# A change to a kernel

A Trainium2 kernel in raw Bass. Each change is traced through the code before it is run; then its result is given, and at the end why.

## The inputs

From the reference program:

~~~python
D_MODEL = 1024
BATCH = 1
SEQ = 256
DEPTH = 2
HEAD_DIM = 64
POOL_WIDTH = D_MODEL // 4
POOL_WINDOWS = (2, 4, 8, 16)
N_POOL_GROUPS = len(POOL_WINDOWS)
POOL_GROUP_DIM = POOL_WIDTH // N_POOL_GROUPS
CONV_WIDTH = (3 * D_MODEL) // 8
CONV_KERNEL = 31
SGU_WIDTH = D_MODEL - POOL_WIDTH - CONV_WIDTH
SGU_HEADS = SGU_WIDTH // HEAD_DIM
CHUNK = 128
D_MIX = POOL_WIDTH + CONV_WIDTH + SGU_WIDTH
D_IN = POOL_WIDTH + 2 * CONV_WIDTH + 2 * SGU_WIDTH
D_FF = ((8 * D_MODEL // 3 + 127) // 128) * 128
N_EXPERTS = 8
TOP_K = 2
D_FF_EXPERT = 7 * D_MODEL // 2
N_MOD = 6
EPS = 1e-6
CTX_LEN = 256
GRID_W = 64
HG_WIDTH = D_MODEL // 2
HG_DIM = 128
HG_HEADS = HG_WIDTH // HG_DIM
CHUNK_2 = 64
DA_WIDTH = D_MODEL // 4
DA_HEADS = 4
DA_V = DA_WIDTH // DA_HEADS
DA_QK = DA_V // 2
DA_QK_WIDTH = DA_HEADS * 2 * DA_QK
Q_BLOCK = 128
ROPE_THETA = 10000.0
ROPE_AXIS_DIM = DA_QK // 2
FT_WIDTH = D_MODEL // 4
FT_GROUPS = 4
MIX_WIDTH = HG_WIDTH + DA_WIDTH + FT_WIDTH
def setup_inputs(seed=0):
    out = dict(first_inputs(seed))
    for name, value in second_inputs(seed + 1).items():
        if name != "x":
            out[name + "_2"] = value
    return out
def setup_inputs(seed=0):
    import zlib
    import numpy as np
    out = dict(_drawn_inputs(seed))
    spreads = {}
    factors = {'conv_b': 5.903,
     'conv_ln_b': 4.011,
     'router_b': 4.011,
     'norm_g_2': 3.037,
     'hg_lb_logits_2': 8.0,
     'hg_onorm_2': 8.0,
     'da_subln_2': 8.0}
    for name, (base, spread) in spreads.items():
        noise = np.random.default_rng([zlib.crc32(name.encode()), seed]).standard_normal(out[name].shape)
        drawn = base * np.exp(spread * noise) if base else spread * noise
        out[name] = __import__('jax').numpy.asarray(drawn.astype(out[name].dtype))
    for name, factor in factors.items():
        out[name] = (out[name] * factor).astype(out[name].dtype)
    return out
~~~

## The kernel

This version passes the check below. Parts that the changes do not touch are left out, as marked.

~~~python
import math
from contextlib import ExitStack
import numpy as np
import concourse.bass as bass
from concourse import mybir
ALU = mybir.AluOpType
ACT = mybir.ActivationFunctionType
F32 = mybir.dt.float32
U8 = mybir.dt.uint8
I32 = mybir.dt.int32
AX_X = mybir.AxisListType.X
P = 128
D = 1024
KC = D // P
SEQ = 256
# ... lines 16 to 30 left out
HG = 512
HEADS = 4
LEVELS = 7
STRIP = 32
STRIP_LEVEL = 2
# ... lines 36 to 38 left out
class Count:
    def __init__(self):
        self.n, self.k, self.per, self.it = {}, {}, {}, None
    def up(self, sem, by=1):
        s = id(sem)
        if self.it is None:
            self.n[s] = self.n.get(s, 0) + by
            return self.n[s]
        assert s in self.per, sem
        self.k[s] = self.k.get(s, 0) + by
        return self.it * self.per[s] + (self.n.get(s, 0) + self.k[s])
    def at(self, sem):
        s = id(sem)
        now = self.n.get(s, 0) + self.k.get(s, 0)
        return now if self.it is None else self.it * self.per[s] + now
    def begin(self, it, *per):
        self.it, self.per, self.k = it, {id(s): n for s, n in per}, {}
    def end(self, passes):
        for s, n in self.per.items():
            assert self.k.get(s, 0) == n, (self.k.get(s, 0), n)
            self.n[s] = self.n.get(s, 0) + n * passes
        self.it, self.per, self.k = None, {}, {}
# ... lines 61 to 86 left out
LAST_READ = {}
for _r in range(ROUNDS):
    for _k in range(KC):
        for _q, (_bh, _, _, _) in enumerate(strips_of(_r)):
            LAST_READ[gu_slot(_bh, _k)] = (_r, _k, _q)
LAST_READ = {at: n for n, at in LAST_READ.items()}
def shape_constants():
# ... lines 94 to 97 left out
    masks = np.zeros((P, 2, LEVELS - STRIP_LEVEL, STRIP), np.uint8)
    for lv in range(STRIP_LEVEL, LEVELS):
# ... lines 100 to 103 left out
        masks[:, 0, lv - STRIP_LEVEL] = np.take_along_axis(forward, same_strip, 1)
        masks[:, 1, lv - STRIP_LEVEL] = np.take_along_axis(backward, same_strip, 1)
    eye = np.take_along_axis(ident, same_strip, 1)
    band = np.zeros((SEQ, 4, SEQ), np.float32)
    for g, w in enumerate(POOL_WINDOWS):
# ... lines 109 to 137 left out
def program(nc, a, out, stages):
    ctx = ExitStack()
    with ctx:
        def sb(name, shape, dt=F32):
            return ctx.enter_context(nc.sbuf_tensor("sb_" + name, shape, dt))
        def sem(name):
            return ctx.enter_context(nc.semaphore(name))
# ... lines 145 to 154 left out
        mask_words = sb("mask_words", [P, 2 * (LEVELS - STRIP_LEVEL) * STRIP // 4], I32)
        masks = mask_words[:, :].bitcast(U8).rearrange("p (d l t) -> p d l t", d=2, l=LEVELS - STRIP_LEVEL)
# ... lines 157 to 168 left out
        free_marks = sb("free_marks", [1, 16])
# ... lines 170 to 233 left out
        kd_tok = view(0, 2, HG)
        block_prod = view(1024, 2, HG)
        scores = view(2048, 2, 2, HG)
        f_tok = view(4096, 4, 2, HG)
        qT_of = {2: view(8192, HEADS, 4 * P), 3: view(8192, HEADS, TX * P)}
        v_tok = view(10240, 4, HG)
        dvft = view(12288, 4, 512)
        g_tok = view(14336, 4, HG)
        xn_flat = xn[:, :, :].rearrange("p s n -> p (s n)")
        gate_flat = gate_bc[:, :, :].rearrange("p s n -> p (s n)")
        o_tok = part(hT_flat, 0, 4, HG)
        q_dec = part(hT_flat, 2048, 2, 2, HG)
        state = part(mix_flat, 1024, 2, HEADS, P)
        dqk = part(mix_flat, 0, 4, 512)
        bounds = view(14336, 2, 2, HG)
        bound_tmp = view(11264, 2, HG)
        one_less_bound = view(9216, 2, HG)
        dqkT = part(xn_flat, 0, 4, 512)
        f_T = part(xn_flat, 0, 2, HG)
        o_square = part(xn_flat, 1024, 2, HG)
# ... lines 254 to 257 left out
        k_dec = part(gate_flat, 0, 2, 2, HG)
# ... lines 259 to 313 left out
        silu_done = sem("silu_done")
        hb_done = sem("hb_done")
# ... lines 316 to 377 left out
        SGU_BANK = (4, 5, 2)
        LOGIT, TOP, EQ1, CUM, SEL1, EQ2, SEL2, SEL, DIFF, EXPD, W1, W2, COMB, POS = range(14)
        loaded = {}
        final_gain = gate_bc[:, 1, :]
        params2_in = sem("params2_in")
        bounds_exp_in = sem("bounds_exp_in")
        bounds_exp = sem("bounds_exp")
        lam_in = sem("lam_in")
        lam_exp = sem("lam_exp")
        in_copied = sem("in_copied")
        forget_ready = sem("forget_ready")
        roped = sem("roped")
        dqk_turned = sem("dqk_turned")
        dqkT_ready = sem("dqkT_ready")
        attn_scores = sem("attn_scores")
        attn_max = sem("attn_max")
        attn_exp = sem("attn_exp")
        attn_w = sem("attn_w")
        attn_wT = sem("attn_wT")
        attn_wT_sb = sem("attn_wT_sb")
        attn_o = sem("attn_o")
        attn_o_sb = sem("attn_o_sb")
        head_ss = sem("head_ss")
        out_normed = sem("out_normed")
        out_turned = sem("out_turned")
        out_copied = sem("out_copied")
        gates_turned = [sem(f"gates_turned{d}") for d in range(2)]
        gates_T = [sem(f"gates_T{d}") for d in range(2)]
        gates_used = [sem(f"gates_used{d}") for d in range(2)]
# ... lines 407 to 412 stand in the diff
        state_ps = [sem(f"state_ps{d}") for d in range(2)]
        state_done = [sem(f"state_done{d}") for d in range(2)]
        scan_o = [sem(f"scan_o{d}") for d in range(2)]
        o_added = [sem(f"o_added{d}") for d in range(2)]
        SCAN = [(2, 3), (3, 2), (0, 1), (1, 0)]
        LAST = 3
        FIRST = {2: 0, 3: 1, 0: 0, 1: 1}
        MX, NMX, DEN, RDEN, LAM, HS = 24, 26, 28, 30, 32, 36
        def out_bank(L, n, t):
            return (4, 0, 2, 6)[t] + n if L >= 2 and T_OUT[L] == 4 else (4, 6)[t] + n if L >= 2 else (2, 6)[t] + n
        def down_bank(T, n, t):
            return ((4, 5, 0, 1), (2, 3, 4, 5))[n][t] if T == 4 else 2 + 2 * n + t
        def o_bank(d):
            return psum[:, d, :]
        def turn_bank(d):
# ... lines 428 to 433 stand in the diff
            return sum(2 * T_OUT[m] for m in stages if m < L) + (TX if L >= 2 else 0)
        block = ctx.enter_context(nc.Block())
        ada = [a["ada_w"][l].rearrange("(p k) n -> p k n", k=KC) for l in range(2)] + \
              [a["w_mod_2"][l].rearrange("(p k) n -> p k n", k=KC) for l in range(2)]
        w_in1 = [a["w_in"][l].rearrange("(k p) n -> p k n", p=P) for l in range(2)]
        w_out1 = [a["w_out"][l].rearrange("(k p) n -> p k n", p=P) for l in range(2)]
        w_in2 = [a["w_in_2"][l].rearrange("(k p) n -> p k n", p=P) for l in range(2)]
        w_out2 = [a["w_out_2"][l].rearrange("(k p) n -> p k n", p=P) for l in range(2)]
        ffn_gate = a["ffn_w_gate"][0].rearrange("(k p) n -> p k n", p=P)
        ffn_up = a["ffn_w_up"][0].rearrange("(k p) n -> p k n", p=P)
        ffn_down = a["ffn_w_down"][0].rearrange("(k p) n -> p k n", p=P)
        ffn2_in = [a["w_ffn_in_2"][l].rearrange("(k p) n -> p k n", p=P) for l in range(2)]
        ffn2_down = [a["w_ffn_out_2"][l].rearrange("(k p) n -> p k n", p=P) for l in range(2)]
        moe_gate = a["moe_w_gate"][0].rearrange("e (k p) n -> e p k n", p=P)
        moe_up = a["moe_w_up"][0].rearrange("e (k p) n -> e p k n", p=P)
        moe_down = a["moe_w_down"][0].rearrange("e (k p) n -> e p k n", p=P)
        C1_COLS = [(256, 384), (640, 384), (0, 256), (1408, 384), (1024, 384)]
        C2_COLS = [2560, 3072, 1536, 2048, 512, 0, 1024]
        DOWN = [(n, kb) for n in range(2) for kb in range(3)]
        T_IN = [2, 2, 4, 4]
        T_OUT = [2, 2, 4, 2]
        slot_k1024 = [w.rearrange("p k n -> p (k n)").rearrange("p (k n) -> p k n", n=D)
                      for w in [r[:, :, :] for r in ring] + moe_ring[SLOTS:]]
        slot_k2048 = [r[:, :, :].rearrange("p k n -> p (k n)").rearrange("p (k n) -> p k n", n=2048) for r in ring]
        slot_gu = [w.rearrange("p k (h n) -> p k h n", h=2) for w in slot_k1024]
        @block.sync
        def _(sp):
            c = Count()
            L = 0
            def const(dst, src, sem=late_in):
                sp.dma_start(dst, src).then_inc(sem, 16)
                loaded[id(sem)] = loaded.get(id(sem), 0) + 16
            def claim(j, it=0, step=0):
                frd = freed_of(L)[j]
                sp.wait_ge(frd, it + (c.at(frd) + step + 1))
# ... lines 469 to 488 left out
            def ffn(gate, up, down):
# ... lines 490 to 497 left out
                for s, (n, kb) in enumerate(DOWN):
                    plain(down[:, kb * 8:min(kb * 8 + 8, FFC), n * 512:(n + 1) * 512])
                    mods(with_down[s])
            def moe(batch):
                def expert(e):
                    for s in range(21):
# ... lines 504 to 507 left out
                        if s < 14:
                            u, half = divmod(s, 2)
                            for h, w in enumerate((moe_gate, moe_up)):
# ... lines 511 to 531 left out
            for n, name in enumerate(("c", "c_2", "c_ctx_2")):
# ... lines 533 to 547 left out
            def late_consts():
# ... lines 549 to 551 left out
                for l in range(2):
                    for n, name in enumerate(("sgu_ln_g", "sgu_ln_b")):
                        const(sgu_ln[:, 2 * l + n, :], a[name][l:l + 1, :].to_broadcast((P, SGU_W)))
# ... lines 555 to 559 left out
                const(final_gain, a["final_norm_g"].rearrange("(o n) -> o n", o=1).to_broadcast((P, D)))
# ... lines 561 to 565 left out
            for L in stages:
                if L < 2:
                    for s, (lo, w) in enumerate(C1_COLS):
# ... lines 569 to 575 left out
                else:
                    l = L - 2
                    for j, lo in enumerate(C2_COLS[:SLOTS]):
# ... lines 579 to 582 left out
                    for dst, src in ((dft_tok, a["k_dft_tok"].rearrange("(t p) n -> p t n", p=P)),
                                     (dft_ch, a["k_dft_ch"]),
                                     (onorm, a["hg_onorm_2"][l:l + 1, :].to_broadcast((P, P))),
                                     (subln, a["da_subln_2"][l:l + 1, :].to_broadcast((P, 64))),
                                     (lam4, a["da_lambda_2"][l:l + 1].rearrange("o n d -> o (n d)").to_broadcast((P, P)))):
                        sp.dma_start(dst, src).then_inc(params2_in, 16)
                    if l:
                        src = a["hg_lb_logits_2"].rearrange("(o d) l n -> o (d l n)", o=1).to_broadcast((P, 4 * HG))
# ... lines 591 to 610 left out
        def banks(lo, n=1):
# ... lines 612 to 615 left out
        def _(pe):
            c = Count()
# ... lines 618 to 625 left out
            def transpose(dst, src, n=P):
                return pe.transpose(dst, src, ident[0:n, 0:n])
# ... lines 628 to 705 left out
            def mixer1(L):
# ... lines 707 to 731 left out
                for n in range(TX * CC):
                    t, j = n // CC, n % CC
                    dst = psum[:, SGU_BANK[n // 2], (n % 2) * SEQ:(n % 2 + 1) * SEQ]
                    pe.matmul(dst, v_n[:, t, j * P:(j + 1) * P],
                              sgu_wT[:, 2 * j:2 * j + 2, :].rearrange("p h q -> p (h q)"), start=True, stop=False)
                    lo = (L * SGU_HEADS + 2 * j) * P
                    mm = pe.matmul(dst, ones[0:1, :], sgu_bias[0:1, lo:lo + 2 * P], start=False, stop=True)
# ... lines 739 to 750 left out
            def out_proj(L):
                j = [take(L), take(L)]
                for t in range(T_OUT[L]):
                    for n in range(2):
# ... lines 755 to 764 left out
                        if t == T_OUT[L] - 1:
                            owed.append(freed_of(L)[j[n]])
                tile_in()
            def mixer2(L):
                W = T_OUT[L]
                units = [(t, h) for t in range(W) for h in range(HEADS)]
# ... lines 771 to 793 left out
                def values(u):
# ... lines 795 to 799 left out
                    for n, kt in enumerate(kts):
# ... lines 801 to 810 left out
                def tile(j, t, turned=None):
                    dst = tile_bank()
                    for k in range(KC):
                        mm = pe.matmul(dst, hT[:, k, t * P:(t + 1) * P], ring[j][:, k, :],
# ... lines 815 to 822 left out
                def fourier(half, n):
                    dst = tile_bank()
                    s, lo = n // 2, 256 + (n % 2) * P
                    for t in range(TX):
                        if half:
                            mm = pe.matmul(dst[:, 0:SEQ], dft_ch[:, t, :], fu[:, t * SEQ:(t + 1) * SEQ],
                                           start=(t == 0), stop=(t == TX - 1))
                        else:
                            mm = pe.matmul(dst, dvft[:, 2 * s + t, lo:lo + P], dft_tok[:, t, :],
# ... lines 832 to 834 left out
                for n, (b, t) in enumerate(FIRST_TILES[L]):
# ... lines 836 to 864 left out
                for h in range(HEADS):
                    dst = tile_bank()[:, 0:W * P]
                    for k in range(KC):
                        mm = pe.matmul(dst, ring[j][:, k, h * P:(h + 1) * P], hT[:, k, 0:W * P],
# ... lines 869 to 875 left out
                for t in range(W):
# ... lines 877 to 883 left out
                for t in range(W):
# ... lines 885 to 891 left out
                def turn_gates(n):
                    for d, t in enumerate(SCAN[n]):
                        if n:
                            pe.wait_ge(gates_T[d], c.up(gates_T[d]))
                        if n >= 2:
                            pe.wait_ge(state_done[d], c.up(state_done[d]))
                        for h in range(HEADS):
                            tr = transpose(turn_bank(d)[:, h * P:(h + 1) * P], f_tok[:, t, d, h * P:(h + 1) * P])
                        tr.then_inc(gates_turned[d], 1)
                def near(d, dst, k, q):
                    for h in range(HEADS):
                        for b in range(4):
                            at = slice(h * P + STRIP * b, h * P + STRIP * (b + 1))
                            mm = pe.matmul(dst[STRIP * b:STRIP * (b + 1), h * STRIP:(h + 1) * STRIP], k[:, at], q(at),
                                           start=True, stop=True)
                    return mm
                def level(n, d, lv):
                    t = SCAN[n][d]
                    dst, k, q = level_bank(d, lv), k_dec[:, n % 2, d, :], q_dec[:, n % 2, d, :]
                    pe.wait_ge(level_qk[d], c.up(level_qk[d]))
                    if lv == LEVELS - 1:
                        if n and SCAN[n - 1][d] < W:
                            pe.wait_ge(far_scores[d], c.up(far_scores[d], 3))
                        near(d, dst[:, HEADS * STRIP:], k, lambda at: qT[:, at.start // P, t * P + at.start % P:t * P + at.start % P + STRIP])
                    if lv >= STRIP_LEVEL:
                        mm = near(d, dst, k, lambda at: q[:, at])
                    else:
                        m = P >> (lv + 1)
                        for h in range(HEADS):
                            for b in range(1 << lv):
                                key = 2 * m * b + m * d
                                query = 2 * m * b + m * (1 - d)
                                mm = pe.matmul(dst[key:key + m, h * m:(h + 1) * m], k[:, h * P + key:h * P + key + m],
                                               q[:, h * P + query:h * P + query + m], start=True, stop=True)
                    mm.then_inc(level_ps[d], 1)
                def turn_keys(n, d, decayed):
                    pe.wait_ge(gates_T[d], c.at(gates_T[d]) + 1)
                    pe.wait_ge(level_qk[d], decayed)
                    for h in range(HEADS):
                        tr = transpose(turn_bank(d)[:, h * P:(h + 1) * P], k_dec[:, n % 2, d, h * P:(h + 1) * P])
                    tr.then_inc(kd_turned[d], 1)
                def new_state(n, d):
                    t = SCAN[n][d]
                    pe.wait_ge(kd_ready[d], c.up(kd_ready[d]))
                    for h in range(HEADS):
                        mm = pe.matmul(turn_bank(d)[:, h * P:(h + 1) * P], kd_tok[:, d, h * P:(h + 1) * P],
                                       v_tok[:, t, h * P:(h + 1) * P], start=True, stop=True)
                    mm.then_inc(state_ps[d], 1)
                def outputs(n, d):
                    t = SCAN[n][d]
                    if n == LAST:
# ... lines 943 to 949 stand in the diff
                        at = slice(h * P, (h + 1) * P)
                        if n:
                            pe.matmul(o_bank(d)[:, at], q_dec[:, n % 2, d, at], state[:, d, h, :], start=True, stop=False)
                        mm = pe.matmul(o_bank(d)[:, at], scores[:, n % 2, d, at], v_tok[:, t, at], start=(n == 0), stop=True)
                    mm.then_inc(scan_o[d], 1)
                if L == 3:
                    pe.wait_ge(forget_ready, c.up(forget_ready, 8))
                turn_gates(0)
                for n, step in enumerate(SCAN):
                    decayed = [c.up(sem) if n else 0 for sem in level_qk]
                    for lv in reversed(range(LEVELS)):
                        for d in range(2):
                            if step[d] < W:
                                level(n, d, lv)
                        for d in range(2):
                            if n and lv == 6:
                                turn_keys(n - 1, d, decayed[d])
                            if n and lv == 5:
                                new_state(n - 1, d)
                            if n and lv == 4 - d:
                                if SCAN[n - 1][d] < W:
                                    outputs(n - 1, d)
                                else:
                                    c.up(level_put[d], LEVELS - 1)
                        if n < LAST and lv == 1:
                            turn_gates(n + 1)
                for d in range(2):
                    c.up(gates_T[d])
                    outputs(LAST, d)
                for s in range(W // 2):
# ... lines 980 to 982 left out
                for t in range(W):
# ... lines 984 to 986 left out
                    for h in range(HEADS):
# ... lines 988 to 990 left out
                pe.wait_ge(gate_ready, c.up(gate_ready, W // 2))
            def ffn(L, T):
# ... lines 993 to 1006 left out
                for n, (b, t) in enumerate(cover_tiles(T)):
# ... lines 1008 to 1022 left out
                for b in range(len(js), 11):
                    j = take(L)
                    for cc in range(2):
# ... lines 1026 to 1031 left out
                        for half, dst in enumerate(ff_banks(u, T)):
                            lo = half * GU + cc * P
                            for k in range(KC):
                                mm = pe.matmul(dst, ring[j][:, k, lo:lo + P], hT[:, k, 0:T * P],
# ... lines 1036 to 1041 left out
                        if n == 0:
                            pe.wait_ge(hb_done, hidden + 4)
                            for at, (first, t) in enumerate(cover_tiles(T)):
# ... lines 1045 to 1061 left out
                gated = T_OUT[L]
                for s, (n, kb) in enumerate(DOWN):
# ... lines 1064 to 1124 left out
            def scatter(done=scattered):
                if done is scattered:
# ... lines 1127 to 1130 left out
                for t in range(TX):
# ... lines 1132 to 1136 left out
                    mm.then_inc(done, 1)
            def moe(batch):
# ... lines 1139 to 1141 left out
                def expert(first=False, last=False):
# ... lines 1143 to 1147 left out
                    def gate_up(r):
                        for k in range(KC):
                            for q, (bh, g, lo, w) in enumerate(strips_of(r)):
# ... lines 1151 to 1156 left out
                                if (r, k, q) in LAST_READ:
                                    done = freed[LAST_READ[r, k, q] % 7]
                                    if (k, q) == (KC - 1, 3):
                                        owed.append(done)
                                    else:
                                        mm.then_inc(done, 1)
# ... lines 1163 to 1229 left out
            for n, (height, lo) in enumerate(PACKS):
# ... lines 1231 to 1242 left out
            for L in stages:
# ... lines 1244 to 1266 left out
                else:
                    ffn(L, T_OUT[L])
# ... lines 1269 to 1276 left out
        def _(act):
            c = Count()
# ... lines 1279 to 1296 left out
            def square(src, junk, at, done=ss_ready):
                act.activation(junk, src, ACT.Square, accum_out=st[:, at:at + 1]).then_inc(done, 1)
                act.wait_ge(done, c.up(done))
# ... lines 1300 to 1306 left out
            def y_square(done, t, n, bank):
                act.wait_ge(done, c.up(done))
# ... lines 1309 to 1322 left out
            def out_norm(L):
                for t in range(T_OUT[L]):
# ... lines 1325 to 1378 left out
            def mixer2(L):
                W = T_OUT[L]
                units = W * HEADS
                def copied(dst, f):
                    act.wait_ge(proj, c.up(proj))
                    act.activation(dst, psum[:, tiles[0] % 2, 0:dst.shape[1]], f).then_inc(in_copied, 1)
                    tiles[0] += 1
                def attention(u):
                    if 0 <= u - 1 < units:
                        act.wait_ge(attn_wT, c.up(attn_wT))
                        n = 4 if (u - 1) // HEADS < TX else 2
                        act.activation(wT[:, (u - 1) % 2, 0:n, :].rearrange("p k q -> p (k q)"),
                                       psum[:, 6, 0:n * P], ACT.Copy).then_inc(attn_wT_sb, 1)
                    if u < units:
                        act.wait_ge(attn_max, c.up(attn_max))
                        N = 512 if u // HEADS < TX else SEQ
# ... lines 1395 to 1399 left out
                    if 2 <= u < units + 2 and (u - 2) % HEADS == HEADS - 1:
                        act.wait_ge(attn_o, c.up(attn_o, HEADS))
                        act.activation(od_tok[:, (u - 2) // HEADS, :], psum[:, 7, 0:256], ACT.Copy).then_inc(attn_o_sb, 1)
                tiles = [0]
                for n, (b, t) in enumerate(FIRST_TILES[L]):
# ... lines 1405 to 1420 left out
                        attention(n)
                        if fourier_step(L, n):
                            half, f = fourier_step(L, n)
                            copied(mixT[:, 6 + f % 2, (f // 2) * SEQ:(f // 2 + 1) * SEQ] if half else fu, ACT.Copy)
                for t in range(4):
                    copied(v_tok[:, t, :], ACT.Copy)
                    attention(8 + t)
                for h in range(HEADS):
                    copied(qT_of[L][:, h, :], ACT.Silu)
                    attention(12 + h)
                attention(16)
                for t in range(W):
                    copied(g_tok[:, t, :], ACT.Silu)
                    if t == 0:
                        attention(17)
                def heads_out(n, width, lo):
                    act.wait_ge(head_ss, c.up(head_ss))
                    act.activation(st[:, HS:HS + 4 * W], st[:, HS:HS + 4 * W], ACT.Sqrt, bias=eps[:, :], scale=1.0 / width)\
                        .then_inc(root_ready, 1)
                    for t in range(W):
                        act.wait_ge(out_turned, c.up(out_turned))
                        act.activation(mixT[:, lo:lo + n, t * P:(t + 1) * P],
                                       psum[:, 4 + t % 2, 0:n * P].rearrange("p (c t) -> p c t", c=n), ACT.Copy)\
                            .then_inc(out_copied, 1)
                heads_out(2, 64, 4)
                heads = lambda ap: ap.rearrange("p (h n) -> p h n", h=HEADS)
                def gates(n):
                    for d in range(2):
# ... lines 1449 to 1454 stand in the diff
                gates(0)
                for n, step in enumerate(SCAN):
                    if n:
                        for d in range(2):
                            act.wait_ge(kd_turned[d], c.up(kd_turned[d]))
                            act.activation(kd_tok[:, d, :], turn_bank(d), ACT.Copy).then_inc(kd_ready[d], 1)
                    for d in range(2):
                        if step[d] < W:
                            act.wait_ge(level_put[d], c.up(level_put[d], LEVELS - STRIP_LEVEL))
                            for b in range(4):
                                r = slice(STRIP * b, STRIP * (b + 1))
# ... lines 1466 to 1472 stand in the diff
                        if n < LAST and lv == 0:
                            gates(n + 1)
                        for d in range(2):
                            if step[d] < W:
                                act.wait_ge(level_ps[d], c.up(level_ps[d], LEVELS - 1 if lv else 1))
                                m = P >> (lv + 1)
                                for b in range(1 << lv):
                                    key, query = 2 * m * b + m * d, 2 * m * b + m * (1 - d)
                                    ins = act.activation(
                                        heads(scores[key:key + m, n % 2, d, :])[:, :, query:query + m],
                                        level_bank(d, lv)[key:key + m, 0:HEADS * m].rearrange("p (h n) -> p h n", h=HEADS),
                                        ACT.Copy)
                                ins.then_inc(far_scores[d], 1)
                for d in range(2):
                    c.up(gates_used[d])
                for s in range(W // 2):
                    copy_gate(s, (6, 2)[s])
                heads_out(4, P, 0)
                out_norm(L)
            def ffn(L, T):
                ffT, sg = ff_space(T)
                sg_tok, _ = cover_space(T)
                with_gu, with_down = mods_of_ffn(L)
                for n in range(4):
                    if n == cover_turn(T):
                        norm_copy(L, 1, T - 1, 4)
                    act.wait_ge(gu_done, c.up(gu_done))
                    act.activation(sg_tok[:, n, :], psum[:, n, 0:GU], ACT.Silu).then_inc(silu_done, 1)
# ... lines 1501 to 1586 left out
            for L in stages:
# ... lines 1588 to 1608 left out
                else:
                    ffn(L, T_OUT[L])
        @block.vector
        def _(dve):
            c = Count()
# ... lines 1614 to 1620 left out
            def mods_to_columns(M, groups, bank):
                for g in groups:
# ... lines 1623 to 1625 left out
                    ins = TT(at(modcol[:, M % 2, 16 * g:16 * (g + 1), :]),
                             psum[:, bank, lo:lo + 48].rearrange("p (q b s) -> p q b s", q=4, b=4),
                             at(bias.to_broadcast((P, 16, 3))), ALU.add)
# ... lines 1629 to 1653 left out
            def diagonal(dst, L, i, s):
                g = gcol[:, L % 2, i, s, :].rearrange("p (k o) -> p k o", o=1)
                TT(dst, ident[:, :].rearrange("p (o f) -> p o f", o=1).to_broadcast((P, KC, P)),
                   g.to_broadcast((P, KC, P)), ALU.mult).then_inc(diag_ready, 1)
# ... lines 1658 to 1660 left out
            def norm(t, dst=None):
                inverse(RS + t)
                TS(xn[:, t % 2, :] if dst is None else dst, x[:, t, :], st[:, RS + t:RS + t + 1], None, ALU.mult)\
# ... lines 1664 to 1671 left out
            def gated_add(done, t, n, bank):
                dve.wait_ge(done, c.up(done))
# ... lines 1674 to 1681 left out
            def gate_half(done, t, n, bank):
# ... lines 1683 to 1693 left out
            def out_norm(L):
                dve.wait_ge(gate_ready, c.up(gate_ready, max(T_OUT[L] // 2, 1)))
                for t in range(T_OUT[L]):
                    step = gated_add if L < 2 else gate_half
                    step(w_out_done, t, 0, out_bank(L, 0, t))
                    if t:
                        norm_copy(L, 1, t - 1, 4)
                    step(w_out_done, t, 1, out_bank(L, 1, t))
# ... lines 1702 to 1704 left out
            def mixer1(L):
# ... lines 1706 to 1753 left out
                def rows_of(i):
                    return lnw[:, i, :].rearrange("p (o t) -> p o t", o=1).to_broadcast((P, CC, SEQ))
# ... lines 1756 to 1769 left out
            def mixer2(L):
                W = T_OUT[L]
# ... lines 1772 to 1774 left out
                for t in range(TX):
# ... lines 1776 to 1778 left out
                    cos = X(rope[:, t, 0, :]).to_broadcast((P, 16, 32))
                    TT(r1.rearrange("p (g n) -> p g n", g=16), dqk[:, t, :].rearrange("p (g n) -> p g n", g=16), cos, ALU.mult)
                    for h in range(2):
                        sin = rope[:, t, 1, :].rearrange("p (o a h j) -> p o a h j", o=1, a=2, h=2)[:, :, :, h, :]\
                            .to_broadcast((P, 16, 2, 8))
# ... lines 1784 to 1801 left out
                pairs = lam4.rearrange("p (a b d) -> p a b d", a=2, b=2)
                tmp = rope_tmp[:, 0, 0:64].rearrange("p (a d) -> p a d", a=2)
                link(TT(tmp, pairs[:, :, 0, :], pairs[:, :, 1, :], ALU.mult))
# ... lines 1805 to 1814 left out
                def attention_max(u):
                    N = 512 if u // HEADS < TX else SEQ
# ... lines 1817 to 1820 left out
                def attention_weights(u):
                    N = 512 if u // HEADS < TX else SEQ
# ... lines 1823 to 1828 left out
                units = W * HEADS
# ... lines 1830 to 1837 left out
                        if fourier_step(L, n):
                            c.up(in_copied)
                    if n < units:
                        attention_weights(n)
                c.up(in_copied, 8 + W)
                def head_norm(tok, width, gain, times):
                    n = HEADS * width
                    four = lambda ap: ap.rearrange("p (h n) -> p h n", h=HEADS)
                    for t in range(W):
                        tmp = (o_square if times is not None else od_square)[:, t % 2, 0:n]
                        link(TT(tmp, tok[:, t, :], tok[:, t, :], ALU.mult))
                        ins = dve.reduce_sum(st[:, HS + 4 * t:HS + 4 * t + 4], four(tmp), AX_X)
                    ins.then_inc(head_ss, 1)
                    dve.wait_ge(root_ready, c.up(root_ready))
                    link(dve.reciprocal(st[:, HS:HS + 4 * W], st[:, HS:HS + 4 * W]))
                    for t in range(W):
                        r = st[:, HS + 4 * t:HS + 4 * t + 4].rearrange("p (h o) -> p h o", o=1).to_broadcast((P, HEADS, width))
                        o = four(tok[:, t, :])
                        link(TT(o, o, r, ALU.mult))
                        ins = TT(o, o, X(gain).to_broadcast((P, HEADS, width)), ALU.mult)
                        if times is not None:
                            link(ins)
                            ins = TT(tok[:, t, :], tok[:, t, :], times[:, t, :], ALU.mult)
                        ins.then_inc(out_normed, 1)
                dve.wait_ge(attn_o_sb, c.up(attn_o_sb, W))
                head_norm(od_tok, 64, subln, None)
                for s in range(W // 2):
                    diagonal(diag_mix[:, s, :, :], L, 0, s)
                dve.wait_ge(in_copied, c.at(in_copied))
# ... lines 1867 to 1886 stand in the diff
                    want = SCAN[n][d] < W
# ... lines 1888 to 1925 stand in the diff
                        if n:
                            ins = STT(state[:, d, h, :], state[:, d, h, :], whole(n, d)[:, h:h + 1], new, ALU.mult, ALU.add)
                        else:
                            ins = dve.tensor_copy(state[:, d, h, :], new)
                    ins.then_inc(state_done[d], 1)
                def add_outputs(n, d):
                    t = SCAN[n][d]
                    dve.wait_ge(scan_o[d], c.up(scan_o[d]))
                    if n in (0, 2):
                        ins = dve.tensor_copy(o_tok[:, t, :], o_bank(d))
                    else:
                        ins = TT(o_tok[:, t, :], o_tok[:, t, :], o_bank(d), ALU.add)
                    ins.then_inc(o_added[d], 1)
                for n, step in enumerate(SCAN):
                    start_pair(n)
                    for lv in reversed(range(LEVELS)):
                        for d in range(2):
                            level(n, d, lv)
                        for d in range(2):
                            if n and lv == 3 - d:
                                if SCAN[n - 1][d] < W:
# ... lines 1947 to 1952 stand in the diff
                for d in range(2):
                    dve.wait_ge(o_added[d], c.up(o_added[d]))
                head_norm(o_tok, P, onorm, g_tok)
                for s in range(W // 2):
                    diagonal(diag_ffn[:, s, :, :], L, 1, s)
                out_norm(L)
            def ffn(L, T):
                ffT, sg = ff_space(T)
                sg_tok, hb_tok = cover_space(T)
                for n in range(4):
                    if n == cover_turn(T):
                        norm_copy(L, 1, T - 1, 4)
                    dve.wait_ge(silu_done, c.up(silu_done))
                    TT(hb_tok[:, n, :], sg_tok[:, n, :], psum[:, n, GU:2 * GU], ALU.mult).then_inc(hb_done, 1)
                for u in range(2 * cover_loads(T), FFC):
                    dve.wait_ge(silu_done, c.up(silu_done))
                    TT(ffT[:, u, :], sg[:, u % 2, :], ff_banks(u, T)[1], ALU.mult).then_inc(hb_done, 1)
                groups = [(M, n // 4) for loads in sum(mods_of_ffn(L), []) for M, n in loads if n % 4 == 3]
                if groups:
                    dve.wait_ge(mods_turned, c.up(mods_turned, len(groups)))
                for M in sorted({M for M, _ in groups}):
                    mods_to_columns(M, [g for m, g in groups if m == M], 7)
                if groups:
                    layer_columns(L + 1)
                dve.wait_ge(gate_ready, c.up(gate_ready, max(T // 2, 1)))
                step = gated_add if L < 2 else gate_half
                for t in range(T):
                    step(down_done, t, 0, down_bank(T, 0, t))
                for t in range(T):
                    step(down_done, t, 1, down_bank(T, 1, t))
# ... lines 1983 to 1991 left out
            def route():
# ... lines 1993 to 1997 left out
                bias = router_bias.rearrange("p (o e) -> p o e", o=1).to_broadcast((P, TX, E_))
# ... lines 1999 to 2091 left out
            def add_scattered(t, done=scattered):
                dve.wait_ge(done, c.up(done))
# ... lines 2094 to 2106 left out
            for L in stages:
# ... lines 2108 to 2111 left out
                else:
                    mixer2(L)
                if L == 1:
                    norm_copy(1, 1, 1, 4)
                    route()
                    over = moe(0)
                    with dve.If(over > 0):
                        for batch in range(1, BATCHES):
                            moe(batch)
                    dve.tensor_copy(st[:, 60:61], eps[:, :]).then_inc(last_y_copied, 1)
                    norm_copy(2, 0, 2, 4)
                    for t in range(TX):
                        add_scattered(t, last_scattered).then_inc(x_ready, 1)
                        c.up(x_ready)
                    for t in range(TX):
                        inverse(RS + t)
                        STT(x[:, t, :], x[:, t, :], st[:, RS + t:RS + t + 1], final_gain, ALU.mult, ALU.mult)\
                            .then_inc(x_ready, 1)
                        c.up(x_ready)
                        if t == 0:
                            norm_copy(2, 0, 3, 4)
                    for t in range(TX):
                        norm(t)
                    for t in range(TX):
                        norm_copy(2, 0, t, 4)
                else:
                    ffn(L, T_OUT[L])
                    if L == 2:
                        for t in (2, 3):
# ... lines 2141 to 2146 stand in the diff
                pool.memset(free_marks[0:1, n:n + 1], 0.0).then_inc(free, 1)
            pool.memset(ones[:, :], 1.0).then_inc(ones_set, 1)
            pool.memset(pool_bd, 0.0).then_inc(pool_cleared, 1)
            for L in stages:
                if L == 1:
                    pool.wait_ge(x_ready, start_x(1) + TX)
# ... lines 2153 to 2158 stand in the diff
        "conv_ln_g", "conv_ln_b", "sgu_ln_g", "sgu_ln_b", "sgu_w", "sgu_b", "w_out", "ffn_w_gate", "ffn_w_up",
        "ffn_w_down", "router_w", "router_b", "moe_w_gate", "moe_w_up", "moe_w_down", "final_norm_g", "c_2", "ctx_2",
        "c_ctx_2", "w_mod_2", "b_mod_2", "norm_g_2", "w_in_2", "w_out_2", "hg_lb_logits_2", "hg_onorm_2",
        "da_lambda_2", "da_subln_2", "w_ffn_in_2", "w_ffn_out_2"]
def kernel(**inputs):
    import concourse.bacc as bacc
    from concourse.bass_utils import run_bass_kernel_spmd
    nc = bacc.Bacc("TRN2", target_bir_lowering=False, num_devices=1)
    arrays, aps = {}, {}
    for name in _INS:
        arrays[name] = np.ascontiguousarray(inputs[name])
    arrays.update(shape_constants())
    for name, v in arrays.items():
        aps[name] = nc.dram_tensor(name, v.shape, mybir.dt.from_np(v.dtype), kind="ExternalInput").ap()
    out = nc.dram_tensor("out", (1, SEQ, D), F32, kind="ExternalOutput").ap()
    build(nc, aps, out)
    r = run_bass_kernel_spmd(nc, [arrays], core_ids=[0])
    return r.results[0]["out"]
~~~

## The check

Each version is built for the chip and then run in the instruction-level simulator with its race detector on. The run must end, and the outputs must be finite and agree with the reference within bounds. A version can fail by a data race, a semaphore race, a deadlock, NaN or inf, wrong values, a read of memory that it has not written, or a refusal by the build. The simulator fills memory that was never written with NaN and refuses most reads of bytes that still belong to an earlier tile.

## Change 1, to the kernel above

~~~diff
--- before.py
+++ after.py
@@ -407,6 +407,7 @@
         level_qk = [sem(f"level_qk{d}") for d in range(2)]
         level_ps = [sem(f"level_ps{d}") for d in range(2)]
         level_put = [sem(f"level_put{d}") for d in range(2)]
+        blocks_done = [sem(f"blocks_done{d}") for d in range(2)]
         far_scores = [sem(f"far_scores{d}") for d in range(2)]
         kd_turned = [sem(f"kd_turned{d}") for d in range(2)]
         kd_ready = [sem(f"kd_ready{d}") for d in range(2)]
@@ -428,6 +429,14 @@
             return psum[:, 2 + d, :]
         def level_bank(d, lv):
             return psum[:, 4 + 2 * (lv % 2) + d, :]
+        def products(d, m):
+            if m == 1:
+                return f_T[:, d, :]
+            lo = HG - 2 * HG // m
+            return block_prod[:, d, lo:lo + HG // m]
+        def whole(n, d):
+            lo = HG - 8 + 4 * (n % 2)
+            return block_prod[:, d, lo:lo + HEADS]
         def fourier_step(L, n):
             return (n % 2, n // 2) if n < 2 * T_OUT[L] else None
         def start_x(L):
@@ -943,7 +952,7 @@
                         pe.wait_ge(level_qk[d], c.up(level_qk[d]))
                         pe.wait_ge(far_scores[d], c.up(far_scores[d], 3))
                         pe.wait_ge(state_done[d], c.up(state_done[d]))
-                    pe.wait_ge(level_put[d], c.up(level_put[d], LEVELS))
+                    pe.wait_ge(level_put[d], c.up(level_put[d], LEVELS - STRIP_LEVEL))
                     if n and SCAN[n - 1][d] < W:
                         pe.wait_ge(o_added[d], c.up(o_added[d]))
                     for h in range(HEADS):
@@ -1449,6 +1458,8 @@
                         act.wait_ge(gates_turned[d], c.up(gates_turned[d]))
                         if n:
                             act.wait_ge(gates_used[d], c.up(gates_used[d]))
+                            if SCAN[n - 1][d] >= W:
+                                act.wait_ge(level_put[d], c.at(level_put[d]) - (LEVELS - 2))
                         act.activation(f_T[:, d, :], turn_bank(d), ACT.Copy)
                         act.activation(k_dec[:, n % 2, d, :], turn_bank(d), ACT.Identity, bias=ones[:, 0:1], scale=-1.0)\
                             .then_inc(gates_T[d], 1)
@@ -1466,7 +1477,6 @@
                                 ins = act.activation(heads(scores[r, n % 2, d, :])[:, :, r], near_scores[r, n % 2, d, :]
                                                      .rearrange("p (h n) -> p h n", h=HEADS), ACT.Copy)
                             ins.then_inc(far_scores[d], 1)
-                            c.up(level_put[d], STRIP_LEVEL)
                         else:
                             c.up(level_put[d], LEVELS - 1)
                     for lv in (1, 0):
@@ -1867,20 +1877,13 @@
                 qT = qT_of[L]
                 heads = lambda ap: ap.rearrange("p (h n) -> p h n", h=HEADS)
                 near = lambda ap: ap.rearrange("p (h n) -> p h n", h=HEADS)
-                def products(d, m):
-                    if m == 1:
-                        return f_T[:, d, :]
-                    lo = HG - 2 * HG // m
-                    return block_prod[:, d, lo:lo + HG // m]
                 def start_pair(n):
                     for d, t in enumerate(SCAN[n]):
                         dve.wait_ge(gates_T[d], c.up(gates_T[d]))
                         if t < W:
                             TT(heads(q_dec[:, n % 2, d, :]), qT[:, :, t * P:(t + 1) * P], heads(f_T[:, d, :]), ALU.mult)\
                                 .then_inc(level_qk[d], 1)
-                def whole(n, d):
-                    lo = HG - 8 + 4 * (n % 2)
-                    return block_prod[:, d, lo:lo + HEADS]
+                            c.up(level_qk[d])
                 def level(n, d, lv):
                     m = P >> (lv + 1)
                     pairs = HG // (2 * m)
@@ -1888,38 +1891,38 @@
                     to, of = 1 - d, d
                     if want:
                         dve.wait_ge(level_ps[d], c.up(level_ps[d]))
-                    if lv == LEVELS - 2 and not want:
-                        dve.wait_ge(gates_used[d], c.at(gates_used[d]))
-                    elif lv < LEVELS - 1:
-                        dve.wait_ge(level_put[d], c.at(level_put[d]))
+                        if lv == LEVELS - 1:
+                            dve.wait_ge(level_qk[d], c.at(level_qk[d]))
+                    if lv < LEVELS - 1:
+                        dve.wait_ge(blocks_done[d], c.up(blocks_done[d]))
+                        if want:
+                            dve.wait_ge(level_qk[d], c.at(level_qk[d]))
+                        else:
+                            dve.wait_ge(level_put[d], c.at(level_put[d]))
                     g = products(d, m).rearrange("p (n two o) -> p n two o", two=2, o=1)
                     blocks = lambda ap: ap.rearrange("p (n two m) -> p n two m", two=2, m=m)
                     if want:
                         q = blocks(q_dec[:, n % 2, d, :])[:, :, to, :]
                         TT(q, q, g[:, :, of, :].to_broadcast((P, pairs, m)), ALU.mult)
                     k = blocks(k_dec[:, n % 2, d, :])[:, :, of, :]
-                    ins = TT(k, k, g[:, :, to, :].to_broadcast((P, pairs, m)), ALU.mult)
-                    if want or lv == 0:
-                        ins.then_inc(level_qk[d], 1)
-                    dst = whole(n, d) if lv == 0 else products(d, 2 * m)
-                    ins = TT(dst.rearrange("p (n o) -> p n o", o=1), g[:, :, 0, :], g[:, :, 1, :], ALU.mult)
-                    if lv == LEVELS - 1:
-                        ins.then_inc(gates_used[d], 1)
+                    done = level_qk[d] if want or lv == 0 else level_put[d]
+                    TT(k, k, g[:, :, to, :].to_broadcast((P, pairs, m)), ALU.mult).then_inc(done, 1)
+                    c.up(done)
+                    if lv == 0:
+                        c.up(blocks_done[d])
                     if want and lv >= STRIP_LEVEL:
                         s = near(near_scores[:, n % 2, d, :])
                         ps = level_bank(d, lv)
                         if lv == LEVELS - 1:
                             diag = eye[:, :].rearrange("p (o n) -> p o n", o=1).to_broadcast((P, HEADS, STRIP))
                             link(TT(s, near(ps[:, P:2 * P]), diag, ALU.mult))
+                        else:
+                            dve.wait_ge(level_put[d], c.at(level_put[d]))
                         mask = X(masks[:, d, lv - STRIP_LEVEL, :]).to_broadcast((P, HEADS, STRIP))
                         dve.copy_predicated(s, mask, near(ps[:, 0:P])).then_inc(level_put[d], 1)
-                    elif lv < LEVELS - 1:
-                        ins.then_inc(level_put[d], 1)
-                    if lv == LEVELS - 1:
-                        c.up(gates_used[d])
-                    if want or lv < LEVELS - 1:
                         c.up(level_put[d])
                 def update_state(n, d):
+                    dve.wait_ge(blocks_done[d], c.at(blocks_done[d]))
                     dve.wait_ge(state_ps[d], c.up(state_ps[d]))
                     for h in range(HEADS):
                         new = turn_bank(d)[:, h * P:(h + 1) * P]
@@ -1947,6 +1950,7 @@
                                     add_outputs(n - 1, d)
                                 update_state(n - 1, d)
                 for d in range(2):
+                    dve.wait_ge(blocks_done[d], c.at(blocks_done[d]))
                     add_outputs(LAST, d)
                 c.up(o_added[0], 3 if L == 2 else 1)
                 c.up(o_added[1], 3 if L == 2 else 1)
@@ -2141,6 +2145,7 @@
                             norm_copy(3, 0, t, 6)
         @block.gpsimd
         def _(pool):
+            c = Count()
             pool.memset(cond[:, :, :], 0.0).then_inc(cond_cleared, 1)
             pool.memset(eps[:, :], EPS)
             for n, free in enumerate(freed + freed2):
@@ -2153,6 +2158,26 @@
                     pool.dma_start(router, a["router_w"][0].rearrange("(k p) e -> p k e", p=P)).then_inc(router_in, 16)
                     pool.dma_start(router_bias, a["router_b"].to_broadcast((P, E_))).then_inc(router_in, 16)
                     pool.dma_start(iota, a["k_iota"]).then_inc(router_in, 16)
+                if L >= 2:
+                    for n, step in enumerate(SCAN):
+                        for lv in reversed(range(LEVELS)):
+                            for d, t in enumerate(step):
+                                m = P >> (lv + 1)
+                                if lv == LEVELS - 1:
+                                    pool.wait_ge(gates_T[d], c.up(gates_T[d]))
+                                    if n:
+                                        pool.wait_ge(level_qk[d], c.up(level_qk[d], LEVELS + 1 if SCAN[n - 1][d] < T_OUT[L] else 1))
+                                else:
+                                    pool.wait_ge(blocks_done[d], c.at(blocks_done[d]))
+                                g = products(d, m).rearrange("p (n two) -> p n two", two=2)
+                                to = whole(n, d) if lv == 0 else products(d, 2 * m)
+                                pool.tensor_tensor(to, g[:, :, 0], g[:, :, 1], ALU.mult).then_inc(blocks_done[d], 1)
+                                c.up(blocks_done[d])
+                                if lv == LEVELS - 1:
+                                    pool.wait_ge(blocks_done[d], c.at(blocks_done[d]))
+                                    pool.memset(free_marks[0:1, 15:16], 0.0).then_inc(gates_used[d], 1)
+                    for d in range(2):
+                        c.up(level_qk[d], LEVELS + 1)
 def build(nc, a, out, stages=(0, 1, 2, 3)):
     program(nc, a, out, stages)
 _INS = ["x", "c", "ada_w", "ada_b", "mix_norm_g", "ffn_norm_g", "w_in", "pool_w", "pool_scale", "conv_w", "conv_b",
~~~

### Trace

Step 1. The hunks in order.
- A semaphore pair `blocks_done[d]` is added.
- `products` and `whole` move to program scope; they are views of `f_T` and `block_prod`.
- PE `outputs` at LAST and otherwise waits `level_put` by 5 (`LEVELS - STRIP_LEVEL`), not 7.
- ACT `gates(n)` gains a wait on `level_put` when step n-1 is unwanted. ACT drops `c.up(level_put[d], STRIP_LEVEL)`.
- DVE `start_pair` counts `level_qk`. DVE `level` loses the product TT and the `gates_used` increment. Its waits move to `blocks_done`, `level_qk` and `level_put`.
- DVE `update_state` and the tail wait `blocks_done`.
- Pool gets a counter, the chain of products, a memset of `free_marks[0:1, 15:16]` that increments `gates_used`, and waits on `gates_T` and `level_qk`.

Step 2. Shapes on Pool. At lv 6, m = 1: g is `f_T[:, d, :]`, 512 columns, as 256 pairs. The target `products(d, 2)` has lo = 0 and 256 columns. At lv 5, m = 2: 128 pairs go to lo = 256, width 128. At lv 1, m = 32: g is 16 columns at 480, and 8 go to 496. At lv 0, m = 64: g is 8 columns at 496, 4 pairs, to `whole` at 504 or 508, width 4. No level overlaps another, and every operand is fp32 SBUF from partition 0. The Trainium skill's PSUM page forbids GpSimd any PSUM operand; `f_T` and `block_prod` are views of SBUF, so the operands are legal. `f_T`, `block_prod`, `HEADS` and `T_OUT` are all bound before the Pool body runs.

Step 3. Does `blocks_done` count agree? Pool increments once per level per d: 7 a step, 28 a layer. DVE does `c.up(blocks_done[d])` for lv 5 to 0 (six) and one more at lv 0: 7. At step 0, lv 5 waits 1, the lv 6 product that is its g; lv 0 waits 6, the lv 1 product `products(d, 64)`. At step 2, lv 5 waits 15. The tail waits 28. The counts match.

Step 4. `level_qk`. Wanted step: `start_pair` 1 plus seven k multiplies, 8. Unwanted step: only lv 0, 1. PE takes 7 in `level` plus one `decayed` (or the LAST wait): 8, and 1 for unwanted. Pool takes `LEVELS + 1` = 8 or 1 per previous step, and 8 after the last. For L = 3, W = 2, SCAN gives steps 0, 1 unwanted and 2, 3 wanted: Pool's waits are 1, 2, 10 beyond the layer's base, and the end is 18; DVE makes 1+1+8+8 = 18. PE level 6 waits 1 (q_dec formed), level 5 waits 2 (after the lv 6 multiplies), so the meaning is unchanged.

Step 5. `level_put`. Wanted: `copy_predicated` at lv 6 to 2, 5. Unwanted: `done` is `level_put` for lv 6 to 1, 6. PE takes 5 or `LEVELS - 1` = 6; ACT takes 5 or 6. The two dropped increments per wanted step were those of the products at lv 1 and 0, which no longer run on DVE. Scores for lv 1 and 0 reach PE through `far_scores`, still counted 3.

Step 6. `gates_used`. Pool makes 4 per d per layer; ACT takes 3 in `gates(1..3)` and one in `c.up(gates_used[d])` at the end. It fires after `pool.wait_ge(blocks_done[d], c.at(blocks_done[d]))`, when the lv 6 product has landed, so Pool's read of `f_T` is over.

Step 7. Can ACT overwrite `f_T` while DVE still reads it at lv 6? That ordering used to ride on DVE's `gates_used`. Wanted step n-1: ACT has already waited all five `level_put` of that step, and the copies come after the lv 6 multiplies on DVE, a strict FIFO. Unwanted: `c.at(level_put[d]) - (LEVELS - 2)`; in L = 3, `gates(1)` runs after `c.up(level_put[d], 6)`, so the value is base + 1, exactly the lv 6 k multiply. `gates(2)` gives base + 7, step 1's lv 6. The read is over in both cases.

Step 8. Can Pool overwrite products that DVE still reads? At step n lv 6 Pool waits for DVE's lv 0 k multiply of step n-1, the last reader of `products`. `whole(n, d)` alternates between two slots; `whole(n + 2)` is written after step n+1's lv 0 multiply, and `update_state(n)` ran at lv 3 or 2 of step n+1, earlier on DVE. Its own read is guarded: for n = 1, d = 0, the call is in step 2 at lv 3 and `c.at(blocks_done)` is 14 + 3 = 17, beyond the 14 it needs.

Step 9. DVE's own hazards, since the skill's Vector page says the DRAIN does not make a same-engine read-after-write safe. Wanted lv 6: `wait_ge(level_qk, c.at)` covers the q_dec of `start_pair`. Wanted lv < 6: the same wait covers the previous k multiply, and the q multiply issued before it. Unwanted lv < 6: `level_put` at c.at covers the previous k multiply. `copy_predicated` after `copy_predicated`: the new `else: dve.wait_ge(level_put...)`; lv 6 keeps `link`. None is left bare.

Step 10. Pool's own hazards, given the warning that consecutive Pool instructions are no barrier between cores. Each level below lv 6 waits the previous one's `blocks_done[d]`, and lv 6 of the next step comes behind those waits. The repeated memsets of `free_marks` column 15 write partition 0 only, no printed line reads it, and each comes behind Pool's `blocks_done` wait for a product issued after the memset before.

Step 11. Could the engines block in a ring? Pool step n lv 6 needs `gates_T` n and DVE's end of step n-1. `gates(n)` on ACT needs `gates_turned` n, issued by PE at lv 1 of step n-1 after `state_done` of n-2. That needs `update_state(n-2)` in DVE step n-1 at lv 3 or 2, which from Pool needs only the products of step n-1 up to lv 4 or 3. Pool finishes step n-1 without anything from step n. There is no ring. Pool's earlier work, with its `x_ready` wait and router loads in L = 1, precedes this.

Step 12. First Pool write to `block_prod` in each layer: formerly DVE's own order also stood before it. Pool now has `gates_T` alone. ACT's `gates(0)` follows `heads_out(2, 64, 4)`, which waits `head_ss` and every `out_turned`, so DVE's attention work is behind it. What else lies at view offset 1024 is in left-out lines; `diag_mix`, written by DVE after that point, must live through the scan, so it cannot share `block_prod`. On leaving, DVE waits `blocks_done` 28 before the head norm, and later users of the region and of `xn` follow through DVE.

Step 13. PSUM: PE rewrites a level bank at lv - 2 after the k multiply of lv - 1, which DVE issues after the copy at lv. That order is kept.

Step 14. Every count and hazard followed above closes. The riskiest new access is ACT's overwrite of `f_T` beside DVE in unwanted steps, closed by `act.wait_ge(level_put[d], c.at(level_put[d]) - (LEVELS - 2))`; next is Pool's rewrite of `products`, closed by its `level_qk` wait. The residual risk lies in left-out allocations and the semaphore total. The forecast is a pass.

Verdict before the run: it passes the check (chance of passing: 88 in 100).

### Result

The version passed the check. It also gave the right result on a Trainium2 chip.

## Why change 1 passed

A near version failed with a data race:

~~~text
RaceCondition: Single-core race (core 0)
WRITE(sb_arena) without proper synchronization with prior op READ(sb_arena) which is Pool instruction #86, but this WRITE is only synchronized with Pool instructions through #85.
Prior Instruction I-17965 :  PL TensorTensor wait:S[blocks_done0]>=27 out=[dt.float32@sb_arena_set+1532:[[16384, 128], [1, 4]]] in=[dt.float32@sb_arena_set+1520:[[16384, 128], [2, 4]], dt.float32@sb_arena_set+1521:[[16384, 128], [2, 4]]] op=AluOpType.mult  update:S[blocks_done0]++1
[cut]
~~~

From that version to this one:

~~~diff
--- before.py
+++ after.py
@@ -1951,4 +1951,5 @@
                                 update_state(n - 1, d)
                 for d in range(2):
+                    dve.wait_ge(blocks_done[d], c.at(blocks_done[d]))
                     add_outputs(LAST, d)
                 c.up(o_added[0], 3 if L == 2 else 1)
~~~

The easiest place to break it is the end of the scan. Pool's last product, step 3 at lv 0, fills `whole(3, d)`, and nothing in the scan reads it, because `update_state` is called only for steps 0 to 2. DVE's last wait inside `level` is for the lv 1 product, 21 + 6 = 27. Pool's closing `c.up(level_qk[d], LEVELS + 1)` only counts. So without a further wait, later work can reuse the arena while that product is still running.

The near version's message shows this. Its Pool instruction waits `S[blocks_done0]>=27`, reads from offset 1520 = 1024 + 496 and writes 1532 = 1024 + 508, which is `products(0, 64)` into `whole(3, 0)`. Its increment makes 28. The later write was ordered only through #85; its instruction is not named, so which reuse it was stays open (likely a later user of the arena).

The added `dve.wait_ge(blocks_done[d], c.at(blocks_done[d]))` in the tail asks for 28 for each d before `add_outputs(LAST, d)`, so DVE work after it, and whatever is ordered behind that work, follows Pool's last read. The deciding rule comes from the message: a write must be ordered after the earlier read. Before the change DVE made these products in its own queue.

The trace in hindsight. The forecast was right. Steps 3 and 12 decided it: 4 steps of 7 give 28, the tail waits 28, and that wait stands before the head norm and later users of the region. Step 14 ranked the `f_T` overwrite as riskiest; the near version broke at the tail. The pass settles in the simulator the doubt about shared arena bytes in step 12; that the version was built settles the one about semaphore supply in step 14. Those steps rested on left-out allocations; that `diag_mix` "cannot share `block_prod`" was inferred. The chip run gave the right result.

To carry over. When a chain of products moves to another engine, check that its last result, even one nobody reads, is waited for before its buffers are reused; waits inside the loop may stop one increment short.
